# A change to a kernel

A Trainium2 kernel in raw Bass. Each change is traced through the code before it is run; then its result is given, and at the end why.

## The inputs

From the reference program:

~~~python
D_MODEL = 1024
BATCH = 1
SEQ = 512
DEPTH = 1
CHUNK = 64
N_PREV_CHUNKS = 8
HEAD_DIM = 64
N_HEADS_A = 8
REL_CLIP = 128
N_HEADS_B = 8
N_KV_B = 2
N_IDX_HEADS = 8
IDX_DIM = 64
TOPK_MAX = 256
Q_BLOCK = 128
ROPE_THETA = 500000.0
ROT_DIM = HEAD_DIM // 4
D_FF = 2816
EPS = 1e-6
WIDTH_A = N_HEADS_A * HEAD_DIM
WIDTH_B = N_HEADS_B * HEAD_DIM
WIDTH_KV_B = N_KV_B * HEAD_DIM
SPLIT_SIZES = (WIDTH_A, WIDTH_A, WIDTH_A,
               WIDTH_B, WIDTH_KV_B, WIDTH_KV_B,
               N_IDX_HEADS * IDX_DIM, IDX_DIM,
               N_IDX_HEADS,
               D_MODEL, D_MODEL)
D_IN = sum(SPLIT_SIZES)
N_MIXERS = 2
SB_HEADS = 16
SB_HEAD_DIM = D_MODEL // SB_HEADS
LRU_WIDTH = D_MODEL
LRU_BLOCKS = 16
LRU_BLOCK_W = LRU_WIDTH // LRU_BLOCKS
LRU_C = 8.0
CONV_W = 4
NORM_EPS = 1e-6
_drawn_inputs = setup_inputs
def setup_inputs(seed=0):
    out = dict(first_inputs(seed))
    for name, value in second_inputs(seed + 1).items():
        if name != "x":
            out[name + "_2"] = value
    return out
def setup_inputs(seed=0):
    import zlib
    import numpy as np
    out = dict(_drawn_inputs(seed))
    spreads = {}
    factors = {'n1_g': 4.362,
     'n2_g': 4.548,
     'rel_bias': 4.402,
     'n3_g': 6.512,
     'l0_ff1_norm_2': 6.249,
     'l0_mix_norm_2': 4.459,
     'l0_sb_q_norm_2': 8.0,
     'l0_sb_k_norm_2': 8.0,
     'l0_ff2_norm_2': 8.0}
    for name, (base, spread) in spreads.items():
        noise = np.random.default_rng([zlib.crc32(name.encode()), seed]).standard_normal(out[name].shape)
        drawn = base * np.exp(spread * noise) if base else spread * noise
        out[name] = __import__('jax').numpy.asarray(drawn.astype(out[name].dtype))
    for name, factor in factors.items():
        out[name] = (out[name] * factor).astype(out[name].dtype)
    return out
~~~

## The kernel

This version passes the check below. Parts that the changes do not touch are left out, as marked.

~~~python
from contextlib import ExitStack
import numpy as np
import concourse.bass as bass
from concourse import mybir
F32, F32R, BF16 = mybir.dt.float32, mybir.dt.float32r, mybir.dt.bfloat16
ACT, ALU = mybir.ActivationFunctionType, mybir.AluOpType
P = 128
TOK = 512
D = 1024
DT = D // P
FT = 2816 // P
QT = TOK // P
HD = 64
HEADS = 8
SB_HEADS = 16
CHUNK = 64
TOPK = min(256, TOK // 4)
EPS = 1e-6
NSLOT = 4
AHEAD = 2
UK = 8
DOWN = [(0, 8), (8, 16), (16, FT)]
UP_UNITS, DOWN_UNITS = 2 * FT, len(DOWN) * DT
PROJ_UNITS, GATE_UNITS, QKV_UNITS, OUT_UNITS = 23, 3 * DT, 3 * DT, DT
FFN_UNITS = UP_UNITS + DOWN_UNITS
U_FFN1 = 0
U_PROJ = U_FFN1 + FFN_UNITS
U_GATE = U_PROJ + PROJ_UNITS
U_OUT = U_GATE + GATE_UNITS
U_FFN2 = U_OUT + OUT_UNITS
U_FFN3 = U_FFN2 + FFN_UNITS
U_QKV = U_FFN3 + FFN_UNITS
U_SBO = U_QKV + QKV_UNITS
U_FFN4 = U_SBO + OUT_UNITS
UNITS = U_FFN4 + FFN_UNITS
FFN_BASE = [U_FFN1, U_FFN2, U_FFN3, U_FFN4]
FFN_RES, MIX_RES = [0, 2, 3, 5], [1, 4]
S_START, S_FFN1, S_MIX1, S_FINAL, S_FFN3, S_MIX2 = range(6)
T_START, T_FFN1, T_MIX1, T_FINAL, T_FFN3, T_MIX2 = range(6)
G_FINAL = 6
FFN_STAT = [S_START, S_MIX1, S_FINAL, S_MIX2]
FFN_INPUT = [T_START, T_MIX1, T_FINAL, T_MIX2]
KI, QI, KB, VB, QB, QA, KA, VA = range(8)
PROJ = [(KI, 0)] + [(what, t) for what in (QI, QA, KA, VA) for t in range(4)] + [
    (KB, 0), (VB, 0), (QB, 0), (QB, 1), (QB, 2), (QB, 3)]
PROJ_ALONE = 17
ROPE = [n for n, (what, _) in enumerate(PROJ) if what in (KI, QI, KB, QB)]
VALUES = [n for n, (what, _) in enumerate(PROJ) if what in (VA, VB)]
QUERY = (QI, QB, QA)
INDEX = [(i, h) for i in range(1, QT) for h in range(HEADS)]
INDEX_FROM, INDEX_EACH = 6, 3
ROUNDS = TOPK // 8
TOP_FROM, TOP_EACH = 9, 4
STEPS = [(br, i, h) for br in range(2) for i in range(QT) for h in range(HEADS)]
HALF = len(STEPS) // 2
GROUPS = 2 * QT
VALUE_BUFFER = (0, 2, 0, 2, 0)
LAST_STEP = len(STEPS) + 3
BETWEEN = len(PROJ) - PROJ_ALONE + 2 * DT
PROJ_STEPS = HALF - 2
def filled(m):
    if m < 0:
        return 0
    first = (len(PROJ) - PROJ_ALONE) * UK
    if m < PROJ_STEPS:
        return first * (m + 1) // PROJ_STEPS
    return first + 2 * DT * UK * (m + 1 - PROJ_STEPS) // (LAST_STEP + 1 - PROJ_STEPS)
STARTS = [next(m for m in range(LAST_STEP + 1) if filled(m) > UK * n) for n in range(BETWEEN)]
ENDS = [next(m for m in range(LAST_STEP + 1) if filled(m) >= UK * (n + 1)) for n in range(BETWEEN)]
FILL = [(10, 2), (10, 2)]
FAR = -1e30
OUTSIDE = -3.0e38
TAKEN = -3.2e38
TAKEN_BELOW = -3.1e38
def program(nc, weights, consts, consts_b, ropes, rel, gain_cols, head_gains, x, out):
    with ExitStack() as ctx:
        build(nc, ctx, weights, consts, consts_b, ropes, rel, gain_cols, head_gains, x, out)
def build(nc, ctx, weights, consts, consts_b, ropes, rel, gain_cols, head_gains, x, out):
    size = {F32: 4, F32R: 4, BF16: 2}
    fixed = [(nc.sbuf_base + 63) // 64 * 64]
    def place(name, shape, dt=F32, where=fixed):
        tensor = nc.alloc_sbuf_tensor_at(name, shape, dt, offset=where[0])
        where[0] += (int(np.prod(shape[1:])) * size[dt] + 31) // 32 * 32
        assert where[0] <= nc.sbuf_usable_end
        return tensor
    X = place("x_sb", [P, DT, TOK])
    xn_hi = place("xn_hi", [P, DT, TOK], F32R)
    xn_lo = place("xn_lo", [P, DT, TOK], F32R)
    raw = [place(f"raw{s}", [P, UK, P]) for s in range(NSLOT)]
    w_hi = [place(f"w_hi{s}", [P, UK, P], F32R) for s in range(NSLOT)]
    w_lo = [place(f"w_lo{s}", [P, UK, P], F32R) for s in range(NSLOT)]
    rstd = place("rstd", [P, TOK])
    ssq = place("ssq", [P, TOK])
    const = place("const", [P, 3, P])
    ident, mean_all, swap = (const[:, n, :] for n in range(3))
    const_r = place("const_r", [P, 3, P], F32R)
    mean_head_r, minus_upto_r, minus_ones_r = (const_r[:, n, :] for n in range(3))
    const_b = place("const_b", [P, 2, P], BF16)
    ident_b, far_b = const_b[:, 0, :], const_b[:, 1, :]
    gains = place("gains", [P, 7, DT])
# ... lines 101 to 139 left out
    def gate(j):
        return gates[:, (j + 12) % 16, :]
    width = [TOK - P * j for j in range(QT)]
    col = [0, width[0], width[0] + width[1] + width[3], width[0] + width[1]]
    SBW = sum(width)
# ... lines 145 to 157 left out
    PS = ctx.enter_context(nc.psum_tensor("ps", [P, 8, TOK], F32))
    ps_flat = PS[:, :, :].rearrange("p b n -> p (b n)")
    names = """hi_done lo_done unit_done consts_in to_round_in gains_in head_gains_in rope_in bias_in cols_ready
# ... lines 161 to 163 left out
        plain_made rope_scaled swap_done rope_sined rope_added
        wi_made ki_twice wt_turned wt_copied v_made v_turned v_copied
        idx_done relu_done idx_added score_ready top_found top_taken mask_ready bias_ready
        s_done s_biased p_made p_turned pt_copied pv_done inv_made o_normed o_turned o_hi_done
# ... lines 168 to 171 left out
    S = {name: ctx.enter_context(nc.semaphore(name)) for name in names}
    raw_landed = [ctx.enter_context(nc.semaphore(f"raw_landed{s}")) for s in range(NSLOT)]
    x_landed = [ctx.enter_context(nc.semaphore(f"x_landed{k}")) for k in range(DT)]
    def evacuated_1(n):
        what, t = PROJ[n]
        if n in ROPE:
            return S["rope_scaled"], ROPE.index(n) + 1
        if n in VALUES:
            return S["v_made"], VALUES.index(n) + 1
        return S["plain_made"], 1 + t + 4 * (what == KA)
    def evacuated_between(n):
        if n < len(PROJ) - PROJ_ALONE:
            return evacuated_1(PROJ_ALONE + n)
        return S["gate_in"], n + PROJ_ALONE - len(PROJ) + 1
    def unit_between(n):
        return U_PROJ + PROJ_ALONE + n
    def evacuated_2(n):
        t, c = divmod(n, 3)
        return (S["sv_made"], t + 1) if c == 2 else (S["qk_made"], 2 * t + c + 1)
# ... lines 191 to 193 left out
        def load(u, s):
            sp.dma_start(raw[s][:, :, :], weights[u]).then_inc(raw_landed[s], 16)
        def load_next(turn, s):
            sp.wait_ge(S["lo_done"], NSLOT * turn + (s + 1 - NSLOT))
            load(NSLOT * turn + s, s)
# ... lines 199 to 221 left out
        def rest(turn, s):
            pool.wait_ge(S["hi_done"], NSLOT * turn + (s + 1))
            nc.gpsimd.tensor_tensor(w_lo[s][:, :, :], raw[s][:, :, :], w_hi[s][:, :, :].bitcast(F32),
                                    ALU.subtract).then_inc(S["lo_done"], 1)
# ... lines 226 to 231 left out
    def _(pe):
        def unit(u, s, outs, tiles, before=None, start=True, stop=True, part=None):
            k0, k1 = part or (0, len(tiles))
            if k0 == 0:
                pe.wait_ge(S["lo_done"], u + 1)
            for k in range(k0, k1):
                hi, lo = tiles[k]
                if before:
                    before(k)
                opens = start and (k == 0 or outs[k] != outs[k - 1])
                ends = stop and (k == len(tiles) - 1 or outs[k] != outs[k + 1])
                to = PS[:, outs[k], :]
                pe.matmul(to, w_hi[s][:, k, :], hi, start=opens, stop=False)
                pe.matmul(to, w_hi[s][:, k, :], lo, start=False, stop=False)
                last = pe.matmul(to, w_lo[s][:, k, :], hi, start=False, stop=ends)
            if k1 == len(tiles):
                last.then_inc(S["unit_done"], 1)
        xn = [(xn_hi[:, k, :], xn_lo[:, k, :]) for k in range(DT)]
        def mean_square(stat):
            pe.wait_ge(S["ssq_done"], DT * (stat + 1))
            pe.matmul(PS[:, mean_bank(stat), :], mean_all, ssq[:, :], start=True, stop=True)\
              .then_inc(S["ms_done"], 1)
        def first_unit_waits(t, stat):
            def before(k):
                if k == DT - 1 and stat != S_START:
                    mean_square(stat)
                    if stat == S_FINAL:
                        pe.wait_ge(S["ssq2_done"], DT)
                        pe.matmul(PS[:, 5, :], mean_all, scratch[:, 0, :], start=True, stop=True)\
                          .then_inc(S["ms2_done"], 1)
                pe.wait_ge(S["xn_lo_done"], DT * t + k + 1)
            return before
        def ffn_up(n):
            def tile(F, j, before=None):
                u = FFN_BASE[n] + 2 * F
                for g in range(2):
                    unit(u + g, (FFN_BASE[n] + 2 * j + g) % NSLOT, [2 * j + g] * UK, xn, before if g == 0 else None)
            if n:
                pe.wait_ge(S["x_updated"], DT * FFN_RES[n])
            def first_mean(k):
                if k == 1:
                    pe.wait_ge(S["consts_in"], 32)
                    mean_square(S_START)
# ... lines 275 to 281 left out
            def body(it):
                for j in range(4):
                    pe.wait_ge(freed, 4 * it + (freed0 + j - 3))
                    for c, (k0, k1) in enumerate(kinds):
                        n_u = 4 * len(kinds)
                        at_unit = j * len(kinds) + c
                        unit(n_u * it + (u0 + at_unit), (u0 + at_unit) % NSLOT, [j] * (k1 - k0), tiles[k0:k1],
                             (lambda k, k0=k0: ready(k0 + k)) if j == 0 else None,
                             start=(c == 0), stop=(c == len(kinds) - 1))
            with pe.Fori(0, 2) as it:
                body(it)
        def ffn_down(n):
            def ready(k):
                if k == 0:
                    pe.wait_ge(S["h_lo_done"], FT * n + FT - 1)
                if k == FT - 1:
                    pe.wait_ge(S["h_lo_done"], FT * n + FT)
            pe.wait_ge(S["h_made"], FT * n + FT - 1)
            freed, freed0 = (S["x_updated"], DT * FFN_RES[n]) if n else (S["ssq_done"], DT * S_FFN1)
            residual(FFN_BASE[n] + UP_UNITS, DOWN,
                     [(h_hi[:, k, :], h_lo[:, k, :]) for k in range(FT)], ready, freed, freed0)
        def projection_1():
            pe.wait_ge(S["x_updated"], DT * (FFN_RES[0] + 1))
            for n in range(PROJ_ALONE):
                if n >= 4:
                    pe.wait_ge(*evacuated_1(n - 4))
                unit(U_PROJ + n, (U_PROJ + n) % NSLOT, [n % 4] * UK, xn,
                     first_unit_waits(T_FFN1, S_FFN1) if n == 0 else None)
                turn_1(n - 1)
                if n == 2:
                    pe.wait_ge(S["wi_made"], 1)
                    for i in range(QT):
                        last = pe.transpose(PS[:, 4, 8 * i:8 * i + 8],
                                            scratch[HD:HD + HEADS, 2, P * i:P * (i + 1)],
                                            ident[HD:HD + HEADS, HD:HD + HEADS])
                    last.then_inc(S["wt_turned"], 1)
                for m in index_steps(n):
                    i, h = INDEX[m]
                    if m == 0:
                        pe.wait_ge(S["rope_added"], 5)
                        pe.wait_ge(S["ki_twice"], 16)
                    if m == 1:
                        pe.wait_ge(S["rope_sined"], 5)
                    if m >= 2:
                        pe.wait_ge(S["relu_done"], m - 1)
                    r = HD * (h % 2)
                    pe.matmul(PS[:, 5 + m % 2, 0:P * (i + 1)], qi[r:r + HD, h // 2, P * i:P * (i + 1)],
                              ki[r:r + HD, 0:P * (i + 1)], start=True, stop=True).then_inc(S["idx_done"], 1)
            turn_1(PROJ_ALONE - 1)
        def turn_1(n):
            if n < 0:
                return
            if n in ROPE:
                k = ROPE.index(n)
                pe.wait_ge(S["rope_scaled"], k + 1)
                if k == 5:
                    pe.wait_ge(S["v_copied"], 4)
                elif k:
                    pe.wait_ge(S["rope_sined"], k)
                if k == 6:
                    pe.wait_ge(S["v_copied"], 5)
                pe.matmul(PS[:, 7, :], swap, scratch[:, 5, :], start=True, stop=True)\
                  .then_inc(S["swap_done"], 1)
            if n in VALUES:
                v = VALUES.index(n)
                pe.wait_ge(S["v_made"], v + 1)
                if v == 4:
                    pe.wait_ge(S["rope_sined"], 6)
                elif v:
                    pe.wait_ge(S["v_copied"], v)
                for i in range(QT):
                    last = pe.transpose(PS[:, 7, P * i:P * (i + 1)],
                                        scratch[:, VALUE_BUFFER[v], P * i:P * (i + 1)], ident)
                last.then_inc(S["v_turned"], 1)
        def between(m):
            for g in range(filled(m - 1), filled(m)):
                n, k = divmod(g, UK)
                u = unit_between(n)
                if k == 0 and n >= 2:
                    pe.wait_ge(*evacuated_between(n - 2))
                unit(u, u % NSLOT, [2 + n % 2] * UK, xn, part=(k, k + 1))
        def attention_1():
            pe.wait_ge(S["plain_made"], 8)
            pe.wait_ge(S["v_copied"], 4)
            pe.wait_ge(S["relu_done"], len(INDEX))
            for m in range(LAST_STEP + 1):
                if m < len(STEPS):
                    br, i, h = STEPS[m]
                    t, r = (h // 2, HD * (h % 2)) if br == 0 else (h % 4, HD * (h // 4))
                    q = (qa, qb)[br][r:r + HD, t, P * i:P * (i + 1)]
                    k = ka[r:r + HD, t, 0:P * (i + 1)] if br == 0 else kb[r:r + HD, 0:P * (i + 1)]
                    if br == 1 and i == 0 and h < 4:
                        pe.wait_ge(S["rope_added"], 7 + h)
                    if m >= 2:
                        pe.wait_ge(S["s_biased"], m - 1)
                    pe.matmul(PS[:, 4 + m % 2, 0:P * (i + 1)], q, k, start=True, stop=True)\
                      .then_inc(S["s_done"], 1)
                between(m)
                if 1 <= m <= len(STEPS):
                    n = m - 1
                    br, i, h = STEPS[n]
                    pe.wait_ge(S["p_made"], n + 1)
                    if n >= 1:
                        pe.wait_ge(S["pt_copied"], n)
                    for j in range(i + 1):
                        last = pe.transpose(PS[:, 6, P * j:P * (j + 1)],
                                            scratch[:, 2 + n % 2, P * j:P * (j + 1)], ident)
                    last.then_inc(S["p_turned"], 1)
                if 2 <= m < len(STEPS) + 2:
                    n = m - 2
                    br, i, h = STEPS[n]
                    group = n // HEADS
                    pe.wait_ge(S["pt_copied"], n + 1)
                    if h == 0 and group >= 2:
                        pe.wait_ge(S["o_lo_done"], group - 1)
                    if n == HALF:
                        pe.wait_ge(S["v_copied"], 5)
                    for j in range(i + 1):
                        v = va[:, j, HD * h:HD * (h + 1)] if br == 0 else vb[:, j, HD * (h // 4):HD * (h // 4 + 1)]
                        last = pe.matmul(PS[:, group % 2, HD * h:HD * (h + 1)],
                                         scratch[:, 4, P * j:P * (j + 1)], v,
                                         start=(j == 0), stop=(j == i))
                    last.then_inc(S["pv_done"], 1)
                if m % HEADS == 3 and m > HEADS:
                    g = m // HEADS - 1
                    pe.wait_ge(S["o_normed"], g + 1)
                    for c in range(4):
                        last = pe.transpose(PS[:, g % 2, P * c:P * (c + 1)],
                                            ssq[:, P * c:P * (c + 1)], ident)
                    last.then_inc(S["o_turned"], 1)
                if m - 2 in ENDS and ENDS.index(m - 2) < len(PROJ) - PROJ_ALONE:
                    turn_1(PROJ_ALONE + ENDS.index(m - 2))
        def merge():
            pe.wait_ge(S["o_lo_done"], GROUPS)
            o = [(o_hi[br][:, k, :], o_lo[br][:, k, :]) for br in range(2) for k in range(4)]
            for n in range(DT):
                b, u = 4 * (n % 2), U_GATE + 2 * DT + n
                if n >= 2:
                    pe.wait_ge(S["merged"], n - 1)
                unit(u, u % NSLOT, [b] * 4 + [b + 1] * 4, o)
        def mixer_out_1():
            pe.wait_ge(S["gate_in"], 2 * DT)
            pe.wait_ge(S["merged"], DT - 1)
            residual(U_OUT, [(0, DT)], [(m_hi[:, k, :], m_lo[:, k, :]) for k in range(DT)],
                     lambda k: pe.wait_ge(S["m_lo_done"], k + 1), S["x_updated"], DT * MIX_RES[0])
        def project(k0, k1):
            for g in range(k0, k1):
                n, k = divmod(g, UK)
                if k == 0 and n >= 2:
                    pe.wait_ge(*evacuated_2(n - 2))
                unit(U_QKV + n, (U_QKV + n) % NSLOT, [4 + n % 2] * UK, xn,
                     first_unit_waits(T_FFN3, S_FFN3) if n == 0 else None, part=(k, k + 1))
        def head_mean_square(t, c):
            pe.wait_ge(S["qk_sq_split"], 2 * t + c + 1)
            if t == 0 and c == 0:
                pe.wait_ge(S["rms_done"], S_FFN3 + 1)
            if t and c == 0:
                pe.wait_ge(S["sv_split"], t)
            if t and c == 1:
                pe.wait_ge(S["qk_ln"], 2 * t)
            pe.matmul(PS[:, 6 + c, :], mean_head_r, qk_sq[c][0][:, :], start=True, stop=False)
            pe.matmul(PS[:, 6 + c, :], mean_head_r, qk_sq[c][1][:, :], start=False, stop=True)\
              .then_inc(S["qk_ms"], 1)
        def turn_values(t):
            pe.wait_ge(S["sv_made"], t + 1)
            pe.wait_ge(S["qk_ln"], 2 * t + 1)
            for i in range(QT):
                last = pe.transpose(PS[:, 6, P * i:P * (i + 1)], scratch[:, 6, P * i:P * (i + 1)], ident)
            last.then_inc(S["sv_turned"], 1)
        def three(out, a, b, start):
            pe.matmul(out, a[0], b[0], start=start, stop=False, skip_group_check=True)
            pe.matmul(out, a[0], b[1], start=False, stop=False, skip_group_check=True)
            return pe.matmul(out, a[1], b[0], start=False, stop=True, skip_group_check=True)
        def stick_scores(h):
            r, b = HD * (h % 2), h // 2 % 2
            pe.wait_ge(S["qk_split"], 2 * (h // 2) + 2)
            if h:
                pe.wait_ge(S["w_done"], h)
            for j in range(QT):
                three(ps_flat[:, col[j]:col[j] + width[j]],
                      [k[r:r + HD, b, P * j:P * (j + 1)] for k in sb_k],
                      [q[r:r + HD, b, P * j:TOK] for q in sb_q], j < 3)
            for j in (0, 2):
                pe.matmul(ps_flat[:, col[j]:col[j] + P], ident_b, far_b,
                          start=False, stop=True, skip_group_check=True)
            apart = col[3] - col[1]
            two = ps_flat[:, col[1]:col[1] + 2 * apart].rearrange("p (b n) -> p b n", n=apart)[:, :, 0:P]
            pe.matmul(two, ident_b, far_b.unsqueeze(1).broadcast_to([P, 2, P]),
                      start=False, stop=True, skip_group_check=True).then_inc(S["z_done"], 1)
        def cumulate(h):
            pe.wait_ge(S["sp_split"], h + 1)
            for j in range(QT):
                for k in range(j, QT):
                    to = col[j] + P * (k - j)
                    for part in sp:
                        last = pe.matmul(ps_flat[:, to:to + width[k]], (minus_upto_r if k == j else minus_ones_r),
                                         part[:, col[k]:col[k] + width[k]],
                                         start=False, stop=True, skip_group_check=True)
            last.then_inc(S["cum_done"], 1)
        def weigh(h):
            pe.wait_ge(S["w_split"], h + 1)
            pe.wait_ge(S["sv_split"], h // 2 + 1)
            if h:
                pe.wait_ge(S["so_lo_done"], h)
            for j in range(QT):
                last = three(PS[:, 3, P * j:TOK], [v[:, h // 2 % 2, j, :] for v in sb_v],
                             [w[:, col[j]:col[j] + width[j]] for w in sb_w], j == 0)
            last.then_inc(S["sb_pv"], 1)
        so = [(so_hi[:, k, :], so_lo[:, k, :]) for k in range(DT)]
        def out_part(n, k0, k1):
            unit(U_SBO + n, (U_SBO + n) % NSLOT, [(n + 4) % 8] * DT, so,
                 lambda k: pe.wait_ge(S["so_lo_done"], 2 * k + 2), part=(k0, k1))
        def mixer_2():
            pairs = SB_HEADS // 2
            pe.wait_ge(S["x_updated"], DT * (FFN_RES[2] + 1))
            project(0, 2 * UK + 4)
            head_mean_square(0, 0)
            project(2 * UK + 4, 3 * UK)
            head_mean_square(0, 1)
            for h in range(SB_HEADS):
                t, odd = divmod(h, 2)
                at = (3 * (t + 1)) * UK + 12 * odd
                before, behind = FILL[odd]
                stick_scores(h)
                if t + 1 < pairs:
                    if odd:
                        project(at, at + before)
                    else:
                        project(at, at + 2)
                        turn_values(t)
                        project(at + 2, at + before)
                else:
                    if not odd:
                        turn_values(t)
                    if h == SB_HEADS - 2:
                        pe.wait_ge(*evacuated_2(3 * pairs - 1))
                    if h == SB_HEADS - 1:
                        pe.wait_ge(S["sv_split"], pairs)
                    out_part(2 * odd, 0, pairs - 2)
                    out_part(2 * odd + 1, 0, 3)
                if h:
                    weigh(h - 1)
                if odd and t + 1 < pairs:
                    head_mean_square(t + 1, 1)
                cumulate(h)
                if t + 1 < pairs:
                    project(at + before, at + before + behind)
                    if not odd:
                        head_mean_square(t + 1, 0)
                else:
                    out_part(2 * odd + 1, 3, pairs - 2)
            for n in range(2):
                out_part(n, pairs - 2, pairs - 1)
            weigh(SB_HEADS - 1)
            for n in range(2, 4):
                out_part(n, pairs - 2, pairs - 1)
            for n in range(4):
                out_part(n, pairs - 1, pairs)
            for n in range(4, DT):
                out_part(n, 0, DT)
        ffn_up(0)
        ffn_down(0)
        projection_1()
# ... lines 545 to 555 left out
    def _(act):
        def copy(dst, src):
            return nc.scalar.activation(dst, src, ACT.Copy)
        def round_weights(u, s, turn):
            act.wait_ge(raw_landed[s], 16 * turn + 16)
            if not (isinstance(u, int) and u < NSLOT):
                act.wait_ge(S["unit_done"], u + (1 - NSLOT))
            copy(w_hi[s][:, :, :], raw[s][:, :, :]).then_inc(S["hi_done"], 1)
        def ahead(u):
            if u + AHEAD < UNITS:
                round_weights(u + AHEAD, (u + AHEAD) % NSLOT, (u + AHEAD) // NSLOT)
        def ahead_in_loop(it, per, u0, j):
            v = u0 + j + AHEAD
            round_weights(per * it + v, v % NSLOT, (per // NSLOT) * it + v // NSLOT)
        def root_mean_square(stat):
            act.wait_ge(S["ms_done"], stat + 1)
            nc.scalar.activation(scratch[:, 6, :], PS[:, mean_bank(stat), :], ACT.Sqrt, bias=eps_col[:, 0:1])\
              .then_inc(S["rms_done"], 1)
            if stat == S_FINAL:
                act.wait_ge(S["m2_scaled"], 1)
                nc.scalar.activation(scratch[:, 5, :], scratch[:, 4, :], ACT.Sqrt, bias=eps_col[:, 0:1])\
                  .then_inc(S["rms2_done"], 1)
        def first_square(k):
            nc.scalar.activation(first_squares[:, k, :], X[:, k, :], ACT.Square).then_inc(S["sq_done"], 1)
        def square(k, b, stat, n_before):
            if not isinstance(n_before, int) or n_before >= 2:
                act.wait_ge(S["ssq_done"], n_before + (DT * stat - 1))
            nc.scalar.activation(scratch[:, 4 + b, :], X[:, k, :], ACT.Square).then_inc(S["sq_done"], 1)
            if stat == S_FINAL:
                act.wait_ge(S["ssq2_done"], n_before)
                nc.scalar.activation(scratch[:, 1, :], X[:, k, :], ACT.Square,
                                     scale=gains[:, G_FINAL, bass.ds(k, 1)]).then_inc(S["sq2_done"], 1)
        def round_input(k, t):
            nc.scalar.activation(xn_hi[:, k, :], X[:, k, :], ACT.Copy, scale=gains[:, t, bass.ds(k, 1)])\
              .then_inc(S["xn_hi_done"], 1)
# ... lines 591 to 602 left out
                    ahead(u + 1)
                f = FT * n + F if isinstance(F, int) else F + FT * n
                act.wait_ge(S["gate_scaled"], f + 1)
                nc.scalar.activation(scratch[:, j, :], scratch[:, j, :], ACT.Silu).then_inc(S["silu_done"], 1)
                act.wait_ge(S["h_made"], f + 1)
                copy(h_hi[:, F, :], scratch[:, 2 + j, :]).then_inc(S["h_hi_done"], 1)
            tile(0, 0, first=True)
            tile(1, 1)
            with act.Fori(1, FT // 2) as it:
                for j in range(2):
                    ahead_in_loop(it, 4, FFN_BASE[n], 2 * j)
                    ahead_in_loop(it, 4, FFN_BASE[n], 2 * j + 1)
                    tile(2 * it + j, j)
        def residual(u0, per, r, t, stat):
            with act.Fori(0, 2) as it:
                for j in range(4):
                    for c in range(per):
                        ahead_in_loop(it, 4 * per, u0, j * per + c)
                    tail(4 * it + j, j % 2, r, t, stat)
        def tail(k, b, r, t, stat):
            act.wait_ge(S["x_updated"], k + (DT * r + 1))
            square(k, b, stat, k)
            round_input(k, t)
        def projection_1():
            act.wait_ge(S["unit_done"], U_PROJ)
            act.dma_start(rope[:, :, :], ropes).then_inc(S["rope_in"], 16)
            runs = bass.AP(rel.tensor, 1, [[1, P], [rel.shape[1], HEADS], [1, TOK]])
            act.dma_start(bias[:, :, :], runs).then_inc(S["bias_in"], 16)
            for n in range(PROJ_ALONE):
                ahead(U_PROJ + n)
                if n == 0:
                    root_mean_square(S_FFN1)
                if n == 1:
                    act.wait_ge(S["rope_added"], 1)
                    act.dma_start(ki[HD:P, :], ki[0:HD, :]).then_inc(S["ki_twice"], 16)
                copy_values(n - 1)
                for m in index_steps(n):
                    i, h = INDEX[m]
                    act.wait_ge(S["idx_done"], m + 1)
                    if m >= 2:
                        act.wait_ge(S["idx_added"], m - 1)
                    nc.scalar.activation(scratch[:, (1, 4)[m % 2], 0:P * (i + 1)],
                                         PS[:, 5 + m % 2, 0:P * (i + 1)], ACT.Relu).then_inc(S["relu_done"], 1)
            copy_values(PROJ_ALONE - 1)
        def copy_values(n):
            if n not in VALUES:
                return
            v = VALUES.index(n)
            act.wait_ge(S["v_turned"], v + 1)
            dst = vb[:, :, :] if v == 4 else va[:, :, P * v:P * (v + 1)]
            copy(dst, PS[:, 7, :].rearrange("p (i n) -> p i n", i=QT)).then_inc(S["v_copied"], 1)
        def attention_1():
            for m in range(LAST_STEP + 1):
                if m in STARTS:
                    ahead(unit_between(STARTS.index(m)))
                if m < len(STEPS):
                    br, i, h = STEPS[m]
                    act.wait_ge(S["s_biased"], m + 1)
                    if m >= 2:
                        act.wait_ge(S["p_turned"], m - 1)
                    nc.scalar.activation(scratch[:, 2 + m % 2, 0:P * (i + 1)], scratch[:, 1, 0:P * (i + 1)],
                                         ACT.Exp, bias=row_neg_max[:, m:m + 1], scale=-1.0,
                                         accum_out=row_sum[:, m:m + 1]).then_inc(S["p_made"], 1)
                if 1 <= m <= len(STEPS):
                    n = m - 1
                    br, i, h = STEPS[n]
                    act.wait_ge(S["p_turned"], n + 1)
                    if n >= 1:
                        act.wait_ge(S["pv_done"], n)
                    copy(scratch[:, 4, 0:P * (i + 1)], PS[:, 6, 0:P * (i + 1)])\
                        .then_inc(S["pt_copied"], 1)
                if m % HEADS == 3 and m > HEADS:
                    g = m // HEADS - 1
                    br, i = g // QT, g % QT
                    act.wait_ge(S["o_turned"], g + 1)
                    copy(o_hi[br][:, :, P * i:P * (i + 1)], PS[:, g % 2, :].rearrange("p (c n) -> p c n", c=4))\
                        .then_inc(S["o_hi_done"], 1)
                if m - 3 in ENDS and ENDS.index(m - 3) < len(PROJ) - PROJ_ALONE:
                    copy_values(PROJ_ALONE + ENDS.index(m - 3))
        def merge():
            def sigmoids(n):
                for j in (2 * n, 2 * n + 1):
                    act.wait_ge(S["gate_in"], j + 1)
                    nc.scalar.activation(gate(j), gate(j), ACT.Sigmoid).then_inc(S["gate_sig"], 1)
            sigmoids(0)
            for n in range(DT):
                ahead(U_GATE + 2 * DT + n)
                if n + 1 < DT:
                    sigmoids(n + 1)
                act.wait_ge(S["merged"], n + 1)
                copy(m_hi[:, n, :], scratch[:, 5 + n % 2, :]).then_inc(S["m_hi_done"], 1)
        def mixer_2():
            pairs = SB_HEADS // 2
            def head_square(t, c):
                act.wait_ge(S["qk_made"], 2 * t + c + 1)
                nc.scalar.activation(scratch[:, 4 + c, :], scratch[:, c, :], ACT.Square)\
                  .then_inc(S["qk_sq_done"], 1)
                if t:
                    act.wait_ge(S["qk_ms"], 2 * t + c - 1)
                act.wait_ge(S["qk_sq_done"], 2 * t + c + 1)
                copy(qk_sq[c][0][:, :], scratch[:, 4 + c, :]).then_inc(S["qk_sq_hi"], 1)
            def head_rms(t, c):
                act.wait_ge(S["qk_ms"], 2 * t + c + 1)
                nc.scalar.activation(scratch[:, 4 + c, :], PS[:, 6 + c, :], ACT.Ln, bias=eps_col[:, 0:1])\
                  .then_inc(S["qk_ln"], 1)
                act.wait_ge(S["qk_ln"], 2 * t + c + 1)
                nc.scalar.activation(scratch[:, 4 + c, :], scratch[:, 4 + c, :], ACT.Exp, scale=-0.5)\
                  .then_inc(S["qk_inv"], 1)
            def round_values(t):
                act.wait_ge(S["sv_turned"], t + 1)
                copy(sb_v[0][:, t % 2, :, :], PS[:, 6, :].rearrange("p (i n) -> p i n", i=QT))\
                    .then_inc(S["sv_hi"], 1)
            def round_out(h):
                r = HD * (h % 2)
                act.wait_ge(S["sb_pv"], h + 1)
                copy(so_hi[r:r + HD, h // 2, :], PS[r:r + HD, 3, :]).then_inc(S["so_hi_done"], 1)
# ... lines 719 to 788 left out
    def _(dve):
        def multiply(dst, p, q):
            return nc.vector.tensor_tensor(dst, p, q, ALU.mult)
        def scale_two(dst, p, scalar, q):
            return nc.vector.scalar_tensor_tensor(dst, p, scalar, q, ALU.mult, ALU.mult)
        def reciprocal_rms(stat):
            dve.wait_ge(S["rms_done"], stat + 1)
            nc.vector.reciprocal(rstd[:, :], scratch[:, 6, :]).then_inc(S["rstd_ready"], 1)
            dve.wait_ge(S["rstd_ready"], stat + 1)
        def zero_ssq(stat):
            nc.vector.memset(ssq[:, :], 0.0).then_inc(S["ssq_zeroed"], 1)
            dve.wait_ge(S["ssq_zeroed"], stat + 1)
        def tail(k, b, t, stat):
            add_square(k, scratch[:, 4 + b, :], stat)
            split_input(k, t)
        def add_square(k, squares, stat):
            dve.wait_ge(S["sq_done"], k + (DT * stat + 1))
            if not (isinstance(k, int) and k + stat == 0):
                dve.wait_ge(S["ssq_done"], k + DT * stat)
            nc.vector.tensor_tensor(ssq[:, :], ssq[:, :], squares, ALU.add).then_inc(S["ssq_done"], 1)
            if stat == S_FINAL:
                dve.wait_ge(S["sq2_done"], k + 1)
                nc.vector.tensor_tensor(scratch[:, 0, :], scratch[:, 0, :], scratch[:, 1, :], ALU.add)\
                    .then_inc(S["ssq2_done"], 1)
        def split_input(k, t):
            dve.wait_ge(S["xn_hi_done"], k + (DT * t + 1))
            nc.vector.scalar_tensor_tensor(xn_lo[:, k, :], X[:, k, :], gains[:, t, bass.ds(k, 1)],
                                           xn_hi[:, k, :].bitcast(F32), ALU.mult, ALU.subtract)\
                .then_inc(S["xn_lo_done"], 1)
# ... lines 818 to 851 left out
            multiply(scratch[:, 4, :], scratch[:, 4, :], scratch[:, 6, :]).then_inc(S["m2_scaled"], 1)
            dve.wait_ge(S["rms2_done"], 1)
            nc.vector.reciprocal(scratch[:, 5, :], scratch[:, 5, :]).then_inc(S["r2_made"], 1)
            dve.wait_ge(S["r2_made"], 1)
            multiply(rstd[:, :], scratch[:, 5, :], scratch[:, 6, :]).then_inc(S["rstd_ready"], 1)
            dve.wait_ge(S["rstd_ready"], S_FINAL + 1)
        def residual(u0, per, factor, r, t, stat):
            if stat is not None:
                zero_ssq(stat)
            if stat == S_FINAL:
                nc.vector.memset(scratch[:, 0, :], 0.0).then_inc(S["ssq2_zeroed"], 1)
                dve.wait_ge(S["ssq2_zeroed"], 1)
            with dve.Fori(0, 2) as it:
                for j in range(4):
                    update(4 * it + j, j, 4 * per * it + (u0 + per * (j + 1)), factor, r, t, stat, j % 2)
        def update(k, bank, units, factor, r, t, stat, b):
            dve.wait_ge(S["unit_done"], units)
            nc.vector.scalar_tensor_tensor(X[:, k, :], PS[:, bank, :], factor, X[:, k, :],
                                           ALU.mult, ALU.add).then_inc(S["x_updated"], 1)
            if stat is not None:
                dve.wait_ge(S["x_updated"], k + (DT * r + 1))
                tail(k, b, t, stat)
        def evacuate(dst, bank, factor):
            if factor == 1.0:
                return multiply(dst, PS[:, bank, :], rstd[:, :])
            return scale_two(dst, PS[:, bank, :], factor, rstd[:, :])
        def evacuate_1(n):
            what, t = PROJ[n]
            bank = n % 4 if n < PROJ_ALONE else 2 + (n - PROJ_ALONE) % 2
            factor = HD ** -0.5 if what in QUERY else 1.0
            dve.wait_ge(S["unit_done"], U_PROJ + n + 1)
            if what == KI:
                r = slice(HD, HD + HEADS)
                scale_two(scratch[r, 2, :], PS[r, bank, :], HEADS ** -0.5, rstd[r, :]).then_inc(S["wi_made"], 1)
            if n in ROPE:
                k = ROPE.index(n)
                rows = rope_rows(n)
                evacuate(scratch[:, 5, :], bank, factor).then_inc(S["rope_scaled"], 1)
                dve.wait_ge(S["rope_scaled"], k + 1)
                multiply(rope_out(n), scratch[rows, 5, :], rope[rows, 0, :])
            elif n in VALUES:
                v = VALUES.index(n)
                if v >= 2:
                    dve.wait_ge(S["v_turned"], v - 1)
                evacuate(scratch[:, VALUE_BUFFER[v], :], bank, factor).then_inc(S["v_made"], 1)
            else:
                evacuate((qa if what == QA else ka)[:, t, :], bank, factor).then_inc(S["plain_made"], 1)
        def rope_rows(n):
            return slice(0, HD if PROJ[n][0] == KI else P)
        def rope_out(n):
            what, t = PROJ[n]
            return {KI: ki[0:HD, :], QI: qi[:, t, :], KB: kb[:, :], QB: qb[:, t, :]}[what]
        def finish_rope(n):
            if n not in ROPE:
                return
            k = ROPE.index(n)
            rows = rope_rows(n)
            dve.wait_ge(S["swap_done"], k + 1)
            multiply(scratch[rows, 6, :], PS[rows, 7, :], rope[rows, 1, :]).then_inc(S["rope_sined"], 1)
            dve.wait_ge(S["rope_sined"], k + 1)
            nc.vector.tensor_tensor(rope_out(n), rope_out(n), scratch[rows, 6, :], ALU.add)\
                .then_inc(S["rope_added"], 1)
        def projection_1():
            reciprocal_rms(S_FFN1)
            nc.vector.memset(mask[0][:, :], 0.0).then_inc(S["mask_ready"], 1)
            dve.wait_ge(S["bias_in"], 16)
            nc.vector.memset(bias[0:CHUNK, :, 0:CHUNK], FAR).then_inc(S["bias_ready"], 1)
            dve.wait_ge(S["mask_ready"], 1)
            nc.vector.memset(mask[0][0:CHUNK, CHUNK:P], FAR).then_inc(S["mask_ready"], 1)
            dve.wait_ge(S["rope_in"], 16)
            for n in range(PROJ_ALONE):
                if n - 1 in ROPE and n in ROPE:
                    finish_rope(n - 1)
                    evacuate_1(n)
                else:
                    evacuate_1(n)
                    finish_rope(n - 1)
                if n == 2:
                    dve.wait_ge(S["wt_turned"], 1)
                    nc.vector.tensor_copy(w_tok, PS[:, 4, 0:32]).then_inc(S["wt_copied"], 1)
                for m in index_steps(n):
                    add_index(m)
                for k in range(TOP_EACH * (n - TOP_FROM), TOP_EACH * (n - TOP_FROM + 1)):
                    if k >= 0:
                        select(k)
        def add_index(m):
            i, h = INDEX[m]
            W = P * (i + 1)
            relu = scratch[:, (1, 4)[m % 2], 0:W]
            weight = w_tok[:, 8 * i + h:8 * i + h + 1]
            dve.wait_ge(S["relu_done"], m + 1)
            if m == 0:
                dve.wait_ge(S["wt_copied"], 1)
            if h == 0:
                nc.vector.tensor_scalar(mask[i][:, :], relu, weight, None, ALU.mult).then_inc(S["idx_added"], 1)
            else:
                dve.wait_ge(S["idx_added"], m)
                nc.vector.scalar_tensor_tensor(mask[i][:, :], relu, weight, mask[i][:, :],
                                               ALU.mult, ALU.add).then_inc(S["idx_added"], 1)
            if h == HEADS - 1:
                dve.wait_ge(S["idx_added"], m + 1)
                nc.vector.memset(mask[i][0:CHUNK, W - CHUNK:W], OUTSIDE).then_inc(S["score_ready"], 1)
        def select(k):
            i, eight = 1 + k // ROUNDS, top8[:, 8 * (k % 2):8 * (k % 2) + 8]
            if k % ROUNDS == 0:
                dve.wait_ge(S["score_ready"], i)
            if k:
                dve.wait_ge(S["top_taken"], k)
            nc.vector.max(eight, mask[i][:, :]).then_inc(S["top_found"], 1)
            dve.wait_ge(S["top_found"], k + 1)
            nc.vector.match_replace(mask[i][:, :], eight, mask[i][:, :], TAKEN).then_inc(S["top_taken"], 1)
            if k % ROUNDS == ROUNDS - 1:
                dve.wait_ge(S["top_taken"], k + 1)
                nc.vector.tensor_scalar(mask[i][:, :], mask[i][:, :], TAKEN_BELOW, FAR, ALU.is_gt, ALU.mult)\
                    .then_inc(S["mask_ready"], 1)
        def attention_1():
            taken = TOP_EACH * (PROJ_ALONE - TOP_FROM)
            for m in range(LAST_STEP + 2):
                if m < len(STEPS):
                    br, i, h = STEPS[m]
                    W = P * (i + 1)
                    dve.wait_ge(S["s_done"], m + 1)
                    if m == 0:
                        dve.wait_ge(S["bias_ready"], 1)
                    if br == 1 and h == 0:
                        dve.wait_ge(S["mask_ready"], 2 + i)
                    if m >= 1:
                        dve.wait_ge(S["p_made"], m)
                    add = bias[:, h, W - 1::-1] if br == 0 else mask[i][:, :]
                    nc.vector.tensor_tensor_reduce(scratch[:, 1, 0:W], PS[:, 4 + m % 2, 0:W], add,
                                                   -1.0, -FAR, ALU.add, ALU.min,
                                                   row_neg_max[:, m:m + 1]).then_inc(S["s_biased"], 1)
                if m - 1 in ENDS:
                    n = ENDS.index(m - 1)
                    if n < len(PROJ) - PROJ_ALONE:
                        evacuate_1(PROJ_ALONE + n)
                    else:
                        j = n + PROJ_ALONE - len(PROJ)
                        dve.wait_ge(S["unit_done"], unit_between(n) + 1)
                        evacuate(gate(j), 2 + n % 2, 1.0).then_inc(S["gate_in"], 1)
                if m - 3 in ENDS and ENDS.index(m - 3) < len(PROJ) - PROJ_ALONE:
                    finish_rope(PROJ_ALONE + ENDS.index(m - 3))
                if m % HEADS == 1 and m > HEADS:
                    g = m // HEADS - 1
                    dve.wait_ge(S["p_made"], HEADS * (g + 1))
                    nc.vector.reciprocal(row_inv, row_sum[:, HEADS * g:HEADS * (g + 1)]).then_inc(S["inv_made"], 1)
                    dve.wait_ge(S["inv_made"], g + 1)
                    dve.wait_ge(S["pv_done"], HEADS * (g + 1))
                    if g:
                        dve.wait_ge(S["o_turned"], g)
                    multiply(ssq[:, :].rearrange("p (h d) -> p h d", h=HEADS),
                             PS[:, g % 2, :].rearrange("p (h d) -> p h d", h=HEADS),
                             row_inv.unsqueeze(2).broadcast_to([P, HEADS, HD])).then_inc(S["o_normed"], 1)
                if m % HEADS == 4 and m > HEADS:
                    g = m // HEADS - 1
                    br, i = g // QT, g % QT
                    dve.wait_ge(S["o_hi_done"], g + 1)
                    nc.vector.tensor_tensor(o_lo[br][:, :, P * i:P * (i + 1)],
                                            PS[:, g % 2, :].rearrange("p (c n) -> p c n", c=4),
                                            o_hi[br][:, :, P * i:P * (i + 1)].bitcast(F32), ALU.subtract)\
                        .then_inc(S["o_lo_done"], 1)
                if taken < ROUNDS * (QT - 1):
                    select(taken)
                    taken += 1
        def merge():
            for n in range(DT):
# ... lines 1018 to 1030 left out
            def make(t, c):
                n = 3 * t + c
                dve.wait_ge(S["unit_done"], U_QKV + n + 1)
                if c == 2:
                    if t:
                        dve.wait_ge(S["sv_turned"], t)
                    evacuate(scratch[:, 6, :], 4 + n % 2, 1.0).then_inc(S["sv_made"], 1)
                else:
                    evacuate(scratch[:, c, :], 4 + n % 2, 1.0).then_inc(S["qk_made"], 1)
            def split_squares(t, c):
                dve.wait_ge(S["qk_sq_hi"], 2 * t + c + 1)
                nc.vector.tensor_tensor(qk_sq[c][1][:, :], scratch[:, 4 + c, :], qk_sq[c][0][:, :].bitcast(F32),
                                        ALU.subtract).then_inc(S["qk_sq_split"], 1)
# ... lines 1044 to 1053 left out
            def split_values(t):
                dve.wait_ge(S["sv_hi"], t + 1)
                hi, lo = (part[:, t % 2, :, :] for part in sb_v)
                nc.vector.tensor_tensor(lo, PS[:, 6, :].rearrange("p (i n) -> p i n", i=QT), hi.bitcast(F32),
                                        ALU.subtract).then_inc(S["sv_split"], 1)
            def split_out(h):
                r = HD * (h % 2)
                dve.wait_ge(S["so_hi_done"], h + 1)
                nc.vector.tensor_tensor(so_lo[r:r + HD, h // 2, :], PS[r:r + HD, 3, :],
                                        so_hi[r:r + HD, h // 2, :].bitcast(F32), ALU.subtract)\
                    .then_inc(S["so_lo_done"], 1)
# ... lines 1065 to 1141 left out
def mean_bank(stat):
    return 7 if stat == S_FFN3 else 4
def index_steps(n):
    first = INDEX_EACH * (n - INDEX_FROM)
    return range(max(first, 0), max(min(first + INDEX_EACH, len(INDEX)), 0))
def _units(w, width=P):
    k, n = w.shape
    return w.reshape(k // P, P, n // P, P).transpose(2, 1, 0, 3)
def _ffn_units(w_in, w_out):
    up = _units(w_in).reshape(2, FT, P, UK, P).transpose(1, 0, 2, 3, 4).reshape(UP_UNITS, P, UK, P)
    down = np.pad(_units(w_out), ((0, 0), (0, 0), (0, len(DOWN) * UK - FT), (0, 0)))
    down = down.reshape(DT, P, len(DOWN), UK, P).transpose(0, 2, 1, 3, 4).reshape(DOWN_UNITS, P, UK, P)
    return [up, down]
def _mixer_units(w_in, w_a, w_b, w_out):
    width = HEADS * HD
    cut = np.cumsum([width, width, width, width, 2 * HD, 2 * HD, width, HD, HEADS, D])
    qa, ka, va, qb, kb, vb, qi, ki, wi, ga, gb = np.split(w_in, cut, axis=1)
    qb = qb.reshape(D, 2, 4, HD).transpose(0, 2, 1, 3).reshape(D, width)
    ki = np.pad(np.concatenate([ki, wi], axis=1), ((0, 0), (0, P - HD - HEADS)))
    proj = [_units(np.ascontiguousarray(w)) for w in (ki, qi, qa, ka, va, kb, vb, qb)]
    both = np.concatenate([_units(w_a), _units(w_b)], axis=2)
    gate = np.stack([_units(np.ascontiguousarray(ga)), _units(np.ascontiguousarray(gb))], axis=1)
    return proj + [gate.reshape(2 * DT, P, UK, P), both, _units(w_out)]
def _constants():
    rows, cols = np.arange(P)[:, None], np.arange(P)[None, :]
# ... lines 1167 to 1182 left out
def kernel(**inputs):
# ... lines 1184 to 1190 left out
    streams += _ffn_units(i["l0_ff1_w_in_2"], i["l0_ff1_w_out_2"])
    qkv = _units(i["l0_sb_w_qkv_2"]).reshape(3, DT, P, UK, P).transpose(1, 0, 2, 3, 4)
    streams += [qkv.reshape(QKV_UNITS, P, UK, P), _units(i["l0_sb_w_o_2"])]
    streams += _ffn_units(i["l0_ff2_w_in_2"], i["l0_ff2_w_out_2"])
    gain = np.stack([i["n1_g"][0], i["n2_g"][0], i["n3_g"][0], i["l0_ff1_norm_2"], i["l0_mix_norm_2"],
# ... lines 1196 to 1211 left out
    args = [nc.dram_tensor(name, v.shape, mybir.dt.from_np(v.dtype), kind="ExternalInput").ap()
            for name, v in arrays.items()]
    args.append(nc.dram_tensor("out_t", (P, DT, TOK), F32, kind="ExternalOutput").ap())
# ... lines 1215 to 1219 left out
~~~

## The check

Each version is built for the chip and then run in the instruction-level simulator with its race detector on. The run must end, and the outputs must be finite and agree with the reference within bounds. A version can fail by a data race, a semaphore race, a deadlock, NaN or inf, wrong values, a read of memory that it has not written, or a refusal by the build. The simulator fills memory that was never written with NaN and refuses most reads of bytes that still belong to an earlier tile.

## Change 1, to the kernel above

~~~diff
--- before.py
+++ after.py
@@ -50,7 +50,7 @@
 INDEX = [(i, h) for i in range(1, QT) for h in range(HEADS)]
 INDEX_FROM, INDEX_EACH = 6, 3
 ROUNDS = TOPK // 8
-TOP_FROM, TOP_EACH = 9, 4
+TOP_FROM, TOP_EACH = 8, 4
 STEPS = [(br, i, h) for br in range(2) for i in range(QT) for h in range(HEADS)]
 HALF = len(STEPS) // 2
 GROUPS = 2 * QT
@@ -327,7 +327,6 @@
                     r = HD * (h % 2)
                     pe.matmul(PS[:, 5 + m % 2, 0:P * (i + 1)], qi[r:r + HD, h // 2, P * i:P * (i + 1)],
                               ki[r:r + HD, 0:P * (i + 1)], start=True, stop=True).then_inc(S["idx_done"], 1)
-            turn_1(PROJ_ALONE - 1)
         def turn_1(n):
             if n < 0:
                 return
@@ -362,7 +361,6 @@
                 unit(u, u % NSLOT, [2 + n % 2] * UK, xn, part=(k, k + 1))
         def attention_1():
             pe.wait_ge(S["plain_made"], 8)
-            pe.wait_ge(S["v_copied"], 4)
             pe.wait_ge(S["relu_done"], len(INDEX))
             for m in range(LAST_STEP + 1):
                 if m < len(STEPS):
@@ -377,6 +375,8 @@
                     pe.matmul(PS[:, 4 + m % 2, 0:P * (i + 1)], q, k, start=True, stop=True)\
                       .then_inc(S["s_done"], 1)
                 between(m)
+                if m == 0:
+                    turn_1(PROJ_ALONE - 1)
                 if 1 <= m <= len(STEPS):
                     n = m - 1
                     br, i, h = STEPS[n]
@@ -394,8 +394,8 @@
                     pe.wait_ge(S["pt_copied"], n + 1)
                     if h == 0 and group >= 2:
                         pe.wait_ge(S["o_lo_done"], group - 1)
-                    if n == HALF:
-                        pe.wait_ge(S["v_copied"], 5)
+                    if n in (0, HALF):
+                        pe.wait_ge(S["v_copied"], 5 if n else 4)
                     for j in range(i + 1):
                         v = va[:, j, HD * h:HD * (h + 1)] if br == 0 else vb[:, j, HD * (h // 4):HD * (h // 4 + 1)]
                         last = pe.matmul(PS[:, group % 2, HD * h:HD * (h + 1)],
@@ -494,10 +494,11 @@
         def mixer_2():
             pairs = SB_HEADS // 2
             pe.wait_ge(S["x_updated"], DT * (FFN_RES[2] + 1))
-            project(0, 2 * UK + 4)
+            project(0, 2 * UK + 3)
             head_mean_square(0, 0)
-            project(2 * UK + 4, 3 * UK)
+            project(2 * UK + 3, 2 * UK + 5)
             head_mean_square(0, 1)
+            project(2 * UK + 5, 3 * UK)
             for h in range(SB_HEADS):
                 t, odd = divmod(h, 2)
                 at = (3 * (t + 1)) * UK + 12 * odd
@@ -643,7 +644,6 @@
                         act.wait_ge(S["idx_added"], m - 1)
                     nc.scalar.activation(scratch[:, (1, 4)[m % 2], 0:P * (i + 1)],
                                          PS[:, 5 + m % 2, 0:P * (i + 1)], ACT.Relu).then_inc(S["relu_done"], 1)
-            copy_values(PROJ_ALONE - 1)
         def copy_values(n):
             if n not in VALUES:
                 return
@@ -663,6 +663,8 @@
                     nc.scalar.activation(scratch[:, 2 + m % 2, 0:P * (i + 1)], scratch[:, 1, 0:P * (i + 1)],
                                          ACT.Exp, bias=row_neg_max[:, m:m + 1], scale=-1.0,
                                          accum_out=row_sum[:, m:m + 1]).then_inc(S["p_made"], 1)
+                if m == 0:
+                    copy_values(PROJ_ALONE - 1)
                 if 1 <= m <= len(STEPS):
                     n = m - 1
                     br, i, h = STEPS[n]
@@ -931,8 +933,8 @@
                     nc.vector.tensor_copy(w_tok, PS[:, 4, 0:32]).then_inc(S["wt_copied"], 1)
                 for m in index_steps(n):
                     add_index(m)
-                for k in range(TOP_EACH * (n - TOP_FROM), TOP_EACH * (n - TOP_FROM + 1)):
-                    if k >= 0:
+                if TOP_FROM <= n < PROJ_ALONE - 1:
+                    for k in range(TOP_EACH * (n - TOP_FROM), TOP_EACH * (n - TOP_FROM + 1)):
                         select(k)
         def add_index(m):
             i, h = INDEX[m]
@@ -965,7 +967,7 @@
                 nc.vector.tensor_scalar(mask[i][:, :], mask[i][:, :], TAKEN_BELOW, FAR, ALU.is_gt, ALU.mult)\
                     .then_inc(S["mask_ready"], 1)
         def attention_1():
-            taken = TOP_EACH * (PROJ_ALONE - TOP_FROM)
+            taken = TOP_EACH * (PROJ_ALONE - 1 - TOP_FROM)
             for m in range(LAST_STEP + 2):
                 if m < len(STEPS):
                     br, i, h = STEPS[m]
~~~

### Trace

1. The hunks in order.
 - `TOP_FROM` 9 to 8: top-k selection on Vector, `mask[i]`, `top8`, `score_ready`.
 - PE `projection_1`: the last `turn_1(16)` is removed (bank 7, scratch value buffer, `v_turned`).
 - PE `attention_1`: the opening wait `v_copied >= 4` is removed.
 - PE `attention_1`: `turn_1(16)` is issued at m == 0, after scores 0 and `between(0)`.
 - PE: a wait on `v_copied` 4 at n == 0, and 5 at n == HALF.
 - PE `mixer_2`: `head_mean_square(0, 0)` and `(0, 1)` move relative to the `project` parts (banks 4 to 7).
 - ACT: `copy_values(16)` moves from the end of `projection_1` to m == 0 of `attention_1`, after exp 0.
 - DVE: selection runs for 8 <= n < 16; `taken` starts at 4*(17-1-8).

2. Selection counts. Before: n = 9..16 gives 8*4 = 32 selects. After: n = 8..15 gives k = 0..31, and `taken = 4*(16-8) = 32`. ROUNDS = 128//8 = 16, since TOPK = min(256, 128) = 128. So 32 of 48 selects, then 16 in attention. The counts agree. The remaining selects belong to i = 3, one per m for m = 0..15, as before.

3. Is `score_ready` met in program order on Vector? Index steps at n: first = 3*(n-6). n=6: 0..2, n=7: 3..5, n=8: 6..8. m=7 is i=1, h=7, and its memset gives `score_ready` 1. `select(0)` at n=8 waits for 1, after `add_index(6..8)` in the same turn. Closed. `select(16)` (i=2) is at n = 12; score 2 comes from m=15, at n = 11 (15..17). Closed. `select(32)` (i=3) runs at attention m = 0; m=23 is at n=13. Closed.
 `select(0)` reads `mask[1]` written by the memset, ordered by the semaphore; m=8 writes `mask[2]`, a different tile. `mask_ready` order: two memsets give 2, then `select(15)` gives 3 and `select(31)` gives 4. The attention wait `2 + i` for i=1 is 3, so the values stay consistent.
 
4. Can a select on Vector in n=8..15 block PE? PE waits for `evacuated_1(n-4)`, and Vector never waits on PE inside select. No cycle. At n=16 Vector does `evacuate_1(16)`, `finish_rope(15)` (nothing, as 15 is not in ROPE) and no selects.

5. Which unit is 16? PROJ: index 0 KI, 1-4 QI, 5-8 QA, 9-12 KA, 13-16 VA, 17 KB, 18 VB, 19-22 QB. So 16 is VA t=3, v = 3, `VALUE_BUFFER[3] = 2`. `evacuate_1(16)` waits `v_turned >= 2` and writes `scratch[:, 2, :]`, raising `v_made` to 4. `turn_1(16)` reads `scratch[:, 2, :]` into bank 7, `v_turned` 4.

6. Who else writes `scratch[:, 2, :]`? ACT at attention m writes `scratch[:, 2 + m % 2, 0:P*(i+1)]`. At m = 0 that is slot 2, columns 0:128 (i = 0). Previously PE issued `turn_1(16)` and then waited `v_copied >= 4` before scores 0, so exp 0 followed the transposes. Now the question is whether exp 0 can overwrite slot 2 before the transposes of `turn_1(16)` have read it.
 ACT at m = 0: `if m in STARTS: ahead(...)`, then `act.wait_ge(S["s_biased"], 1)`, no `p_turned` wait (m < 2), then Exp into `scratch[:, 2, 0:128]`. `s_biased` 1 comes from Vector, which waits for `s_done` 1, `bias_ready` 1. `s_done` 1 is the increment on the score matmul 0 on PE, which is now issued before `turn_1(16)`.
 PE after score 0: `between(0)`, with `filled(0) = 6*8*1//62 = 0` (HALF = 32, PROJ_STEPS = 30, so 48//30 = 1). `filled(0) = 48*1//30 = 1`, so one part, g = 0: `unit(U_PROJ+17, k=0)`, which waits `lo_done` for that unit. Then `turn_1(16)` waits `v_made >= 4` and transposes four blocks from slot 2.

7. Does any line keep ACT's Exp 0 after those transposes? ACT waits only for `s_biased` 1. Vector's score 0 waits are `s_done` 1, `bias_ready`, none on `v_turned`. PE score 0 waits `plain_made` 8 and `relu_done` 24, none on `v_turned` 4. The copy `copy_values(16)`, which waits `v_turned >= 4`, is placed after Exp 0 on ACT. `ahead(unit_between(0))` at m = 0: it rounds weights with a wait on `unit_done` of an earlier unit (u + AHEAD - 3, i.e. unit 16 of the projection done), which says nothing about transposes issued later. So nothing orders the write of slot 2 columns 0:128 after the transposes' read.

8. Is the slot assignment possibly different? `scratch[:, VALUE_BUFFER[v], ...]` with `VALUE_BUFFER = (0, 2, 0, 2, 0)`, v = `VALUES.index(16)`. VALUES = [13, 14, 15, 16, 18]; index of 16 is 3, buffer 2. The Exp slot is `2 + 0 % 2 = 2`. Both are `scratch[:, 2, 0:128]`. The conflict stands: reader transpose i=0, columns 0:128; writer Exp 0.

9. Is the conflict real in time? PE's gap between score 0's completion and the transpose read is the three matmuls of one k part, about 512 columns each; these are float32r, whose rate the Trainium skill does not give. The Exp path is score 0, a Vector reduce at W=128, then an ACT activation, a few hundred ns each. The `between(0)` part can also wait for `lo_done` of unit U_PROJ+17, whose rounding by ACT `ahead(U_PROJ+15)` occurred earlier. Either way the race is in the ordering; a detector working from semaphores sees it. If the transpose won in time, values would be right, yet the pair would stay unordered.

10. A further write check: does Exp 0 also race with `evacuate_1(16)`'s write of slot 2? Vector's `evacuate_1(16)` precedes its score-0 reduce on the same engine, and Vector queue is FIFO; yet the skill's DRAIN page warns that only a read-after-write on the same engine is unsafe. The `s_biased` increment follows completion of a later Vector instruction, so this is ordered in practice. It does not add a worse fault.

11. Bank 7 and the rest. `turn_1(16)` writes bank 7 after `v_copied >= 3`; the next user is `turn_1(17)` (ROPE k=5), which waits `v_copied >= 4`. Closed. Deadlock: ACT Exp 0 needs score 0, already issued; `copy_values(16)` needs `turn_1(16)`, which needs `v_made` 4, from Vector earlier. PE at m=1 waits `p_made` 1. No cycle. PV at n=0 is at m=2, waiting `v_copied` 4, issued by ACT at m=0. Closed. ACT's `pt_copied` copy to `scratch[:, 4]` is untouched. Score banks 4 and 5 follow `relu_done` 24; `scratch[:, 1]` is written by Vector after its own `add_index` reads at n=13. Closed.

12. `mixer_2`. `project(0, 19)`, then `head_mean_square(0,0)` needing `qk_sq_split` 1 (unit 0 evacuated) and `rms_done` 4+1. First-unit waits cover the mean into bank 7 at k = 7 of unit 0; `head_mean_square(0,0)` writes bank 6. `head_mean_square(0,1)` at g = 21 writes bank 7, needs `qk_sq_split` 2 (unit 1, done at g = 16) and follows the `rms_done` wait. g ranges 0..19, 19..21, 21..24 tile the 24 parts. Unit 2 is open in bank 4 while banks 6 and 7 are used, so no bits are disturbed. `lo_done` for unit 2 is independent of these waits, being fed by earlier `ahead` calls only if the ACT lines place them so; those lines are partly left out. No fault is shown.

13. Forecast. The one fault with a traced path is the Exp of step 0 overwriting `scratch[:, 2, 0:128]`, which `turn_1(16)` still has to read, with no semaphore between them. It is met at the start of attention, before `mixer_2`. If the overwrite wins, `va` would also be wrong, but the unordered pair is reported first by the race detector. The expected result is a data race.

Verdict before the run: it fails with a data race (chance of passing: 4 in 100).

### Result

The version failed with a data race.

~~~text
RaceCondition: Single-core race (core 0)
WRITE(scratch_76) without proper synchronization with prior op READ(scratch_76) which is PE instruction #2044, but this WRITE is only synchronized with PE instructions through #2040.
Prior Instruction I-1347 :  PE Matmult wait:S[v_copied]>=3 out=[dt.float32@ps_set+3584:[[4096, 128], [1, 128]]] in=[dt.float32@const_66_set:[[384, 128], [1, 128]], dt.float32@scratch_76_set+1024:[[3584, 128], [1, 128]]] start_tensor_calc=True stop_tensor_calc=True is_transpose=True tile_size=(128, 128) tile_position=(0, 0) 
Current Instruction I-6961 : ACT Activation wait:S[s_biased]>=1 out=[dt.float32@scratch_76_set+1024:[[3584, 128], [1, 128]], dt.float32@small_73_set+96:[[232, 128], [1, 1]]] in=[dt.float32@scratch_76_set+512:[[3584, 128], [1, 128]], dt.float32@small_73_set+160:[[232, 128], [1, 1]], -1, 0] func=ActivationFunctionType.Exp  update:S[p_made]++1
~~~

## Trying a fix

Step 7 found it: the Exp, released by `s_biased` >= 1, overwrites `scratch` at +1024, slot 2, which PE #2044, a transpose of `turn_1(16)`, still reads. Slot 3 supplies the order without delaying Exp 0: only Exp 1 overwrites it, and score 1 follows those transposes on PE.

~~~diff
--- before.py
+++ after.py
@@ -55,5 +55,5 @@
 HALF = len(STEPS) // 2
 GROUPS = 2 * QT
-VALUE_BUFFER = (0, 2, 0, 2, 0)
+VALUE_BUFFER = (0, 2, 0, 3, 0)
 LAST_STEP = len(STEPS) + 3
 BETWEEN = len(PROJ) - PROJ_ALONE + 2 * DT
~~~

Exp 1 waits for `s_biased` 2, hence `s_done` 2, issued after `turn_1(16)`. Exp 0 meets only older readers of slot 2, covered by the earlier `v_turned` wait. Slot 3's feed-forward uses end before `evacuate_1(16)`, and no printed projection line uses it. No count changes. The remaining risk is the earlier `head_mean_square(0, 1)`: left-out Vector lines could evacuate unit 2 before splitting its squares, which would deadlock. Chance of passing: 82 in 100.

The patched version passed the check.

The run bears out slot 3 for `scratch[:, VALUE_BUFFER[v], ...]` in the simulator; the patched version was not run on a chip. The patch cures the fault, adds no wait and gives up nothing of the change. Its "only Exp 1 overwrites it" is false: odd steps share slot 3, and Exp 1 is the first of them. That slot 3's feed-forward uses end before `evacuate_1(16)` rests partly on left-out lines. Another place, not tried, is ACT: a wait for `v_turned` >= 4 before Exp 0.

## Why change 1 failed

A slot's next writer must be ordered after its last reader. The passing kernel had that order: `turn_1(PROJ_ALONE - 1)` stood before the scores, with `pe.wait_ge(S["v_copied"], 4)` between them.

The Trainium skill's architecture page calls unsynced concurrent access to the same memory a real hazard. A chip could transpose Exp results into `va` (not run).

The trace in hindsight. The forecast was right, and steps 6 to 8 decided it.

Step 6 first wrote "6*8*1//62 = 0"; it corrected itself to 48*1//30 = 1.

Step 7's "unit 16 of the projection done" is false: the wait `unit_done` >= U_PROJ+16 proves indices only through 15.

Step 10's "only a read-after-write on the same engine is unsafe" is false: the VectorE page says that DRAIN does not make that case safe, and that does not make the other cases safe.

Step 12 rested partly on left-out lines. The patched version keeps that reordering and passes, which settles the doubt for the simulator. Step 9's timing remains open.

To carry over. When a read of a shared scratch slot is moved behind the instruction whose semaphore releases the slot's next writer, check which slot each side uses at that exact step, and what still orders the writer after the read. When an entry of a buffer table is changed, recheck every reuse wait and the next writer of the new slot.
